# A change to a kernel

A Trainium2 kernel in raw Bass. Each change is traced through the code before it is run; then its result is given, and at the end why.

## The inputs

From the reference program:

~~~python
D_MODEL = 2048
BATCH = 1
SEQ = 256
DEPTH = 1
CHUNK = 64
Q_BLOCK = 128
MLA_HEADS = 16
QK_NOPE = 128
QK_ROPE = 64
V_HEAD = D_MODEL // MLA_HEADS
Q_LORA = 512
KV_LORA = 256
ROPE_THETA = 10000.0
CONV_CH = 1024
CONV_WIDTH = 31
MEM_LEN = 256
MEM_HEADS = 4
MEM_HEAD_DIM = D_MODEL // MEM_HEADS
D_FF = ((-(-8 * D_MODEL // 3)) + 255) // 256 * 256
N_IN = Q_LORA + KV_LORA + QK_ROPE + 2 * CONV_CH + 2 * D_MODEL
EPS = 1e-6
NEG_INF = -1e30
kernel_name = "hybrid_mla_conformer_gated_block"
_drawn_inputs = setup_inputs
def setup_inputs(seed: int = 0) -> dict:
    key = jax.random.key(seed)
    ks = jax.random.split(key, 32)
    f32 = jnp.float32
    L = DEPTH
    def w(k, shape, fan_in):
        return jax.random.normal(k, shape, f32) * (fan_in ** -0.5)
    def gain(k, shape):
        return 1.0 + 0.02 * jax.random.normal(k, shape, f32)
    def bias(k, shape):
        return 0.02 * jax.random.normal(k, shape, f32)
    x = jax.random.normal(ks[0], (BATCH, SEQ, D_MODEL), f32)
    mem = jax.random.normal(ks[1], (BATCH, MEM_LEN, D_MODEL), f32)
    offset = jax.random.randint(ks[2], (BATCH, 1), 0, 4096, dtype=jnp.int32)
    positions = (offset + jnp.arange(SEQ, dtype=jnp.int32)[None, :]).astype(jnp.int32)
    return {
        "x": x,
        "mem": mem,
        "positions": positions,
        "norm_mix": gain(ks[3], (L, D_MODEL)),
        "w_in": w(ks[4], (L, D_MODEL, N_IN), D_MODEL),
        "b_conv_in": bias(ks[5], (L, 2 * CONV_CH)),
        "norm_cq": gain(ks[6], (L, Q_LORA)),
        "w_uq": w(ks[7], (L, Q_LORA, MLA_HEADS * (QK_NOPE + QK_ROPE)), Q_LORA),
        "norm_ckv": gain(ks[8], (L, KV_LORA)),
        "w_ukv": w(ks[9], (L, KV_LORA, MLA_HEADS * (QK_NOPE + V_HEAD)), KV_LORA),
        "w_dw": w(ks[10], (L, CONV_WIDTH, CONV_CH), CONV_WIDTH),
        "b_dw": bias(ks[11], (L, CONV_CH)),
        "ln_conv_g": gain(ks[12], (L, CONV_CH)),
        "ln_conv_b": bias(ks[13], (L, CONV_CH)),
        "w_pw2": w(ks[14], (L, CONV_CH, D_MODEL), CONV_CH),
        "b_pw2": bias(ks[15], (L, D_MODEL)),
        "w_o": w(ks[16], (L, D_MODEL, D_MODEL), D_MODEL),
        "norm_cross": gain(ks[17], (L, D_MODEL)),
        "norm_mem": gain(ks[18], (L, D_MODEL)),
        "w_q_mem": w(ks[19], (L, D_MODEL, D_MODEL), D_MODEL),
        "w_kv_mem": w(ks[20], (L, D_MODEL, 2 * D_MODEL), D_MODEL),
        "w_o_mem": w(ks[21], (L, D_MODEL, D_MODEL), D_MODEL),
        "norm_ffn": gain(ks[22], (L, D_MODEL)),
        "w_gate": w(ks[23], (L, D_MODEL, D_FF), D_MODEL),
        "w_up": w(ks[24], (L, D_MODEL, D_FF), D_MODEL),
        "w_down": w(ks[25], (L, D_FF, D_MODEL), D_FF),
        "norm_final": gain(ks[26], (D_MODEL,)),
    }
def setup_inputs(seed=0):
    import zlib
    import numpy as np
    out = dict(_drawn_inputs(seed))
    spreads = {}
    factors = {'norm_mix': 6.791,
     'b_conv_in': 7.061,
     'norm_cq': 8.0,
     'norm_ckv': 8.0,
     'b_dw': 3.741,
     'ln_conv_g': 6.968,
     'ln_conv_b': 7.746,
     'b_pw2': 4.701,
     'norm_cross': 8.0,
     'norm_mem': 8.0,
     'norm_ffn': 4.021,
     'norm_final': 2.896}
    for name, (base, spread) in spreads.items():
        noise = np.random.default_rng([zlib.crc32(name.encode()), seed]).standard_normal(out[name].shape)
        drawn = base * np.exp(spread * noise) if base else spread * noise
        out[name] = __import__('jax').numpy.asarray(drawn.astype(out[name].dtype))
    for name, factor in factors.items():
        out[name] = (out[name] * factor).astype(out[name].dtype)
    return out
~~~

## The kernel

This version passes the check below. Parts that the changes do not touch are left out, as marked.

~~~python
import math
from contextlib import ExitStack
import numpy as np
import concourse.bass as bass
from concourse import mybir
F32 = mybir.dt.float32
F32R = mybir.dt.float32r
I32 = mybir.dt.int32
ACT = mybir.ActivationFunctionType
ALU = mybir.AluOpType
AX = mybir.AxisListType
ds = bass.ds
P = 128
TOK = 256
NB = TOK // P
D = 2048
DK = D // P
CH = 512
Q_LORA, KV_LORA, ROPE, NOPE, VH = 512, 256, 64, 128, 128
# ... lines 20 to 22 left out
MEM_HEADS = 4
D_FF = 5632
FK = D_FF // P
EPS = 1e-6
MLA_SCALE = float(NOPE + ROPE) ** -0.5
MEM_SCALE = float(D // MEM_HEADS) ** -0.5
NEG = -1e30
HALF = TOK + P
UQ = 2 * (NOPE + ROPE)
# ... lines 32 to 40 stand in the diff
T_A, T_B, T_C = 0, 16, 48
T_E, T_D, T_F = 144, 208, 224
T_G, T_H, T_I, T_J = 256, 288, 320, 496
# ... lines 44 to 51 stand in the diff
VECS = [("norm_mix", 16), ("norm_cross", 16), ("norm_mem", 16), ("norm_ffn", 16),
        ("b_conv_in", 16), ("norm_cq", 4), ("norm_ckv", 2), ("b_dw", 8), ("ln_conv_g", 8), ("ln_conv_b", 8)]
ROW, _n = {}, 0
for _name, _rows in VECS:
    ROW[_name] = _n
    _n += _rows
NVEC = _n
def program(nc, x, memT, positions, vecs, w_in, w_uq, w_ukv, w_dwT, w_pw2, b_pw2, w_o, w_q_mem, w_kv_mem,
# ... lines 60 to 67 left out
    with ctx:
        def sb(stack, name, shape, dt=F32):
            return stack.enter_context(nc.sbuf_tensor(name, shape, dt))
        def sem(name):
            return ctx.enter_context(nc.semaphore(name))
        ident = sb(ctx, "ident", [P, P])
# ... lines 74 to 83 left out
        key_h = row_r
        stage = sb(ctx, "stage", [P, NB, CH])
# ... lines 86 to 94 left out
        ssum = sb(ctx, "ssum", [P, 8, NB])
# ... lines 96 to 100 left out
        negmax = sb(ctx, "negmax", [P, NB, 2])
        rowsum = sb(ctx, "rowsum", [P, NB, 2])
        rowinv = sb(ctx, "rowinv", [P, NB, 2])
# ... lines 104 to 139 left out
        oT = [sb(middle, f"oT{j}", [P, DK, TOK], F32R) for j in range(2)]
        memKT = sb(middle, "memKT", [P, DK, TOK])
        memV = sb(middle, "memV", [P, NB, D])
        probs_m = sb(middle, "probs_m", [P, NB, TOK])
# ... lines 144 to 146 left out
        x_f = [sb(middle, "x_f", [P, 4, TOK])[:, :, :], row_bc[:, 0:4 * TOK].rearrange("p (k t) -> p k t", t=TOK)]
        memqT = [sb(middle, f"memqT{j}", [P, 4, TOK], F32R) for j in range(2)]
        probs_mT = [sb(middle, f"probs_mT{j}", [P, NB, TOK], F32R) for j in range(2)]
        val_h = [sb(middle, f"val_h{j}", [P, NB, CH], F32R) for j in range(2)]
# ... lines 151 to 159 left out
        sc = ctx.enter_context(nc.psum_tensor("sc", [P, 2, CH], F32))
        ov = ctx.enter_context(nc.psum_tensor("ov", [P, CH], F32))
        xt = ctx.enter_context(nc.psum_tensor("xt", [P, CH], F32))
# ... lines 163 to 168 left out
        stage_full = sem("stage_full")
        turned = sem("turned")
# ... lines 171 to 193 left out
        scores_ready, scores_read = sem("scores_ready"), sem("scores_read")
        max_ready, exp_done = sem("max_ready"), sem("exp_done")
        inv_ready = sem("inv_ready")
        probs_turned, probs_out = sem("probs_turned"), sem("probs_out")
        pv_done, gated_step, branch_a = sem("pv_done"), sem("gated_step"), sem("branch_a")
        conv_step = sem("conv_step")
        ln_turned, bn_step, ln_ready, ln_back, silu_ready, convT_hi, convT_lo = (sem(n) for n in
# ... lines 201 to 206 stand in the diff
            ("m_norm", "m_turned", "m_out", "m_pv", "o_hi", "o_done"))
        key_hi, key_lo, val_hi, val_lo, m_out_hi = (sem(n) for n in
            ("key_hi", "key_lo", "val_hi", "val_lo", "m_out_hi"))
        x_new, x_turned, x_gained, x_hi_out, x_lo_out = (sem(n) for n in
            ("x_new", "x_turned", "x_gained", "x_hi_out", "x_lo_out"))
        silu_done, act_turned, act_hi_out, act_lo_out = (sem(n) for n in
            ("silu_done", "act_turned", "act_hi_out", "act_lo_out"))
# ... lines 214 to 217 left out
        def vcol(name, k):
            return vecT[:, ds(k + ROW[name], 1)] if not isinstance(k, int) else \
                vecT[:, ROW[name] + k:ROW[name] + k + 1]
        def cols(start, n):
            return slice(start, start + n) if isinstance(start, int) else ds(start, n)
# ... lines 223 to 230 left out
        def _(sp):
            def tile(base, t, src, kt, n, ahead=0):
# ... lines 233 to 235 left out
                dst = raw[:, s, 0:kt * n].rearrange("p (k n) -> p k n", k=kt)
                sp.dma_start(dst, src).then_inc(raw_full[s], 16)
            def x_piece(lo, hi, done):
                sp.dma_start(xs[:, :, lo:hi], x_v[:, :, lo:hi]).then_inc(done, 16)
# ... lines 240 to 281 left out
            for b in range(NB):
                for c in range(2, 4):
                    at = slice(c * CH, (c + 1) * CH)
# ... lines 285 to 288 left out
        def _(pe):
            mm = nc.tensor.matmul
# ... lines 291 to 317 left out
            def turn_stage(q, fills):
                pe.wait_ge(stage_full, fills)
                for g in range(2):
                    turn_group(q, g, [stage[:, b, (2 * g + k) * P:(2 * g + k + 1) * P]
                                      for k in range(2) for b in range(NB)])
            def operand_ready(q):
                pe.wait_ge(turned_out[0], q + 1)
                pe.wait_ge(turned_out[1], q + 1)
# ... lines 326 to 487 left out
            def tile_products(base, t, pos, n_tiles, lhs, k0, kt, n, chunk):
# ... lines 489 to 491 left out
                for b in range(NB):
                    if first:
                        pe.wait_ge(acc_free[b], chunk)
                    for k in range(kt):
                        hi = lhs[0][:, k0 + k, b * P:(b + 1) * P]
                        lo = lhs[1][:, k0 + k, b * P:(b + 1) * P]
# ... lines 498 to 552 left out
            def pointwise(c, first):
                for t in range(4):
# ... lines 555 to 557 left out
                    if t == 2 and not first:
                        turn_stage(c + (Q_D - 1), 2 * c + 2 * S_D)
            pointwise(0, True)
            with pe.Fori(1, 4) as c:
# ... lines 562 to 565 left out
            def x_operand(t, done, q):
                if t in (0, 2, 4):
                    pe.wait_ge(x_lo_out, done + t // 2 + 1)
                if t == 6:
                    operand_ready(q)
            for t in range(8):
                if t % 2 == 0:
                    operand_ready(Q_D + t // 2)
                products(T_F, t, 8, mixT, 2 * t, 2, CH, C_F)
                if t == 2:
# ... lines 576 to 635 stand in the diff
                x_operand(t, 3, Q_H)
                products(T_I, t, 8, crossT, 2 * t, 2, CH, C_I)
                if t == 1:
                    turn_stage(Q_H, 2 * (S_H + 4))
            for t in range(8):
                products(T_I + 8, t, 8, crossT, 2 * t, 2, CH, C_I + 1)
            with pe.Fori(1, D_FF // CH) as i:
# ... lines 643 to 652 left out
            def last_tiles(base):
                for b in range(NB):
                    for t in range(20, 24):
# ... lines 656 to 659 left out
                        for k in range(kt):
                            hi, lo = (actT[j][:, k0 + k, b * P:(b + 1) * P] for j in range(2))
# ... lines 662 to 676 left out
        def _(act):
            fn = nc.scalar.activation
            def split_hi(base, t, width=TW):
# ... lines 680 to 683 left out
                fn(w_hi[:, s, 0:width], raw[:, s, 0:width], ACT.Copy).then_inc(hi_done, 1)
            def acc_full(b, chunk, last_tile):
                if b == 0:
                    act.wait_ge(acc0_full, chunk + 1)
                else:
                    act.wait_ge(tile_done, last_tile)
            def turned_hi_part(g, count, dst, gain=None, scale=1.0):
                act.wait_ge(turned, count)
                if gain is None:
                    fn(dst[0].rearrange("p k t -> p (k t)"), tp[:, g, :], ACT.Copy, scale=scale)\
                        .then_inc(turned_hi, 1)
                else:
                    for k in range(2):
                        ins = fn(dst[k], tp[:, g, k * TOK:(k + 1) * TOK], ACT.Copy, scale=gain[k])
                    ins.then_inc(turned_hi, 1)
            def sum_squares(n, norm, b, c, src, scale=None):
# ... lines 700 to 702 left out
                fn(junk[:, 0:src.shape[-1]], src, ACT.Square,
                   accum_out=sq[:, norm, b, cols(c, 1)], **kw).then_inc(square_sum, 1)
            tables = [0]
            def load_table(function):
# ... lines 707 to 709 left out
                fn(table_out[:, :], minus_half[:, 0:1], function).then_inc(table_loaded, 1)
# ... lines 711 to 808 left out
            def queries_out(p, q, first):
# ... lines 810 to 812 left out
                fn(qnT[:, :, :].rearrange("p h t -> p (h t)"), tp[:, 0, :], ACT.Copy).then_inc(turned_out[0], 1)
                act.wait_ge(turned, 2 * q + 2)
                fn(qrT[:, :], tp[:, 1, 0:TOK], ACT.Copy).then_inc(turned_out[1], 1)
            def probs_evicted(p, first):
# ... lines 817 to 819 left out
                fn(probsT[:, :, :], sc[:, :, 0:HALF], ACT.Copy).then_inc(probs_out, 1)
            def exponentials(p):
                act.wait_ge(max_ready, 2 * p + 2)
                for h in range(2):
                    for b, (at, keys) in enumerate(((0, P), (P, TOK))):
                        fn(probs[:, h, at:at + keys], probs[:, h, at:at + keys], ACT.Exp,
                           bias=negmax[:, b, h:h + 1], accum_out=rowsum[:, b, h:h + 1]).then_inc(exp_done, 1)
# ... lines 827 to 833 left out
            def operand_hi(g):
                dst, k0 = mem_rows(g)
# ... lines 836 to 838 left out
            def gate_and_pair(i, nth, parity=0, last=False):
                first = nth == 0
                for t in range(12):
# ... lines 842 to 848 left out
                    if t == 9:
                        if not first:
                            act.wait_ge(turned, 2 * i + (2 * Q_C - 1))
                            act.wait_ge(rope_ready, i)
                        for b in range(NB):
                            acc_full(b, i * 3 + (C_C + 1), i * 12 + (T_C + 10))
                            fn(q_tok[:, b, :, :].rearrange("p h d -> p (h d)"), acc[:, b, 0:UQ], ACT.Copy,
                               scale=rfac[:, R_CQ, b:b + 1]).then_inc(q_ready, 1)
                            act.wait_ge(q_ready, 2 * i + (b + 1))
                            act.sem_inc(acc_free[b], 1)
                    if t == 10:
# ... lines 860 to 863 left out
                        for b, dst in enumerate((knT[:, :, :].rearrange("p h t -> p (h t)"),
                                                 v_pair[parity][:, :, :, :].rearrange("p b h d -> p (b h d)"))):
                            acc_full(b, i * 3 + (C_C + 2), i * 12 + (T_C + 12))
                            fn(dst, acc[:, b, :], ACT.Copy).then_inc(kv_ready, 1)
# ... lines 868 to 871 left out
                    if first and t == 2:
                        act.wait_ge(g_ready, 1)
                        sigmoid_turned(1, Q_B)
# ... lines 875 to 879 left out
                    if not first:
                        attention(t, i, nth)
            act.wait_ge(r_ready, R_CKV + 1)
            gate_and_pair(0, 0)
            gate_and_pair(1, 1, 1)
            gate_and_pair(2, 2, 0)
            with act.Fori(1, 3) as j:
# ... lines 887 to 894 stand in the diff
                    act.wait_ge(stage_full, fills + (b + 1))
                    act.sem_inc(acc_free[b], 1)
            def keys_out(c, q):
                for g in range(2):
                    act.wait_ge(turned, 2 * q + (g + 1))
                    fn(memKT[:, cols(c * 4 + 2 * g, 2), :].rearrange("p k t -> p (k t)"), tp[:, g, :], ACT.Copy)\
                        .then_inc(turned_out[g], 1)
            def values_out(c, chunk, last_tile):
                for b in range(NB):
                    acc_full(b, chunk, last_tile)
                    fn(memV[:, b, cols(c * CH, CH)], acc[:, b, :], ACT.Copy, scale=rfac[:, R_MEM, b:b + 1])\
                        .then_inc(acc_free[b], 1)
# ... lines 907 to 913 stand in the diff
                attention(t, PAIRS, PAIRS)
# ... lines 915 to 921 stand in the diff
                    if second and t == 1:
                        probs_evicted(PAIRS - 1, False)
            key_chunk(1, True)
            with act.Fori(2, 4) as c:
                key_chunk(c, False)
            for t in range(8):
                if t == 7:
                    values_out(0, C_E + 4, T_E + 40)
                split_hi(T_E + 32, t + 4)
                if t == 1:
                    keys_out(3, Q_K + 3)
                if t == 3:
                    load_table(ACT.Silu)
                if t == 5:
                    for j in range(CT):
                        if j % 2 == 0:
                            act.wait_ge(ln_back, j // 2 + 1)
                        bank = (sc[:, 0, :], sc[:, 1, :], ov[:, :], xt[:, :])[j // 2]
                        ins = fn(conv[:, j, :], bank[:, (j % 2) * TOK:(j % 2 + 1) * TOK], ACT.Silu,
                                 scale=vcol("ln_conv_g", j), bias=vcol("ln_conv_b", j)).then_inc(silu_ready, 1)
# ... lines 942 to 967 left out
            def x_squares(c, fills, z, norm):
                for b in range(NB):
                    act.wait_ge(stage_full, fills + (b + 1))
                    sum_squares(z + b, norm, b, c, stage[:, b, :])
            def x_part_hi(c, done, gain):
                act.wait_ge(x_turned, done + 1)
                for k in range(4):
                    ins = fn(x_f[done % 2][:, k, :], x_f[done % 2][:, k, :], ACT.Copy, scale=vcol(gain, c * 4 + k))
                ins.then_inc(x_gained, 1)
                act.wait_ge(x_gained, done + 1)
                fn(crossT[0][:, cols(c * 4, 4), :], x_f[done % 2], ACT.Copy).then_inc(x_hi_out, 1)
            def x_update(c, tile0, done, s0, z0, norm, gain):
                for t in range(8):
# ... lines 981 to 983 left out
                    if t == 7:
                        x_squares(c, 2 * c + 2 * s0, 2 * c + z0, norm)
            for t in range(8):
                split_hi(T_F, t + 4)
                if t == 2:
                    merged_hi(3, None, 2 * (Q_D + 3))
                if t == 7:
# ... lines 991 to 1049 stand in the diff
                x_update(c, T_H, 3, S_H, Z_H, R_FFN, "norm_ffn")
            def silu_out(chunk, last_tile, n):
                if not (isinstance(n, int) and n == 0):
                    act.wait_ge(stage_full, 2 * n + 2 * S_I)
                for b in range(NB):
                    acc_full(b, chunk, last_tile)
                    fn(silu_g[:, b, :], acc[:, b, :], ACT.Silu, scale=rfac[:, R_FFN, b:b + 1])\
# ... lines 1057 to 1059 left out
            def act_hi(n):
                act.wait_ge(act_turned, n + 1)
                fn(actT[0][:, cols(n * 4, 4), :], act_f[:, :, :], ACT.Copy).then_inc(act_hi_out, 1)
# ... lines 1063 to 1090 left out
            for b in range(NB):
# ... lines 1092 to 1095 left out
                for c in range(2):
                    at = slice(c * CH, (c + 1) * CH)
                    fn(xs[:, b, at], xs[:, b, at], ACT.Copy, scale=rfac[:, R_FIN, b:b + 1]).then_inc(y_left, 1)
# ... lines 1099 to 1101 left out
        def _(dve):
            V = nc.vector
            def split_lo(base, t, width=TW):
                s = t % RING
                dve.wait_ge(hi_done, base + (t + 1))
                V.tensor_tensor(w_lo[:, s, 0:width], raw[:, s, 0:width], w_hi[:, s, 0:width].bitcast(F32),
                                ALU.subtract).then_inc(lo_done, 1)
            def acc_full(b, chunk, last_tile):
                if b == 0:
                    dve.wait_ge(acc0_full, chunk + 1)
                else:
                    dve.wait_ge(tile_done, last_tile)
            def turned_lo_part(g, count, dst, gain=None, scale=1.0):
                dve.wait_ge(turned_hi, count)
                if gain is None:
                    V.scalar_tensor_tensor(out=dst[1][0].rearrange("p k t -> p (k t)"), in0=tp[:, g, :], scalar=scale,
                                           in1=dst[0][0].rearrange("p k t -> p (k t)").bitcast(F32),
                                           op0=ALU.mult, op1=ALU.subtract).then_inc(turned_out[g], 1)
                else:
                    for k in range(2):
                        ins = V.scalar_tensor_tensor(out=dst[1][k], in0=tp[:, g, k * TOK:(k + 1) * TOK],
                                                     scalar=gain[k], in1=dst[0][k].bitcast(F32),
                                                     op0=ALU.mult, op1=ALU.subtract)
                    ins.then_inc(turned_out[g], 1)
# ... lines 1126 to 1365 left out
            def merge(c, chunk, before):
                for b in range(NB):
                    dve.wait_ge(acc_free[b], chunk + 1)
                    V.scalar_tensor_tensor(out=stage[:, b, :], in0=gates[:, b, cols(c * CH + D, CH)], scalar=1.0,
                                           in1=stage[:, b, :], op0=ALU.add, op1=ALU.mult).then_inc(pw_step, 1)
                for b in range(NB):
                    dve.wait_ge(pw_step, before + (b + 1))
                    V.tensor_tensor(stage[:, b, :], stage[:, b, :], gates[:, b, cols(c * CH, CH)], ALU.add)\
                        .then_inc(stage_full, 1)
# ... lines 1375 to 1400 left out
            def x_turn(t, done, fills):
                if t == 0:
                    dve.wait_ge(stage_full, fills)
                    if done >= 2:
                        dve.wait_ge(x_lo_out, done - 1)
                for n in range((0, 3, 6, 9, 12, 14, 16, 16)[t], (3, 6, 9, 12, 14, 16, 16, 16)[t]):
                    i, j = n // 4, n % 4
                    src = stage[32 * i:32 * i + 32, :, :].rearrange("p b (k c) -> p b k c", c=P)
                    dst = x_f[done % 2][32 * j:32 * j + 32, :, :].rearrange("p k (b t) -> p b k t", b=NB)
# ... lines 1410 to 1412 left out
            def new_x(b, c, chunk, last_tile, fills, free=None, turns=None, copied=None, squared=None):
                if free is not None:
                    dve.wait_ge(turned, free)
                if turns is not None:
                    dve.wait_ge(x_turned, turns)
                if copied is not None:
                    dve.wait_ge(x_new, copied)
                    dve.wait_ge(square_sum, squared)
                acc_full(b, chunk, last_tile)
                V.tensor_tensor(stage[:, b, :], acc[:, b, :], xs[:, b, cols(c * CH, CH)], ALU.add)\
                    .then_inc(stage_full, 1)
                dve.wait_ge(stage_full, fills + (b + 1))
                dve.sem_inc(acc_free[b], 1)
            dve.wait_ge(x_back, 64)
            for t in range(8):
                for b in range(NB) if t == 6 else ():
                    new_x(b, 0, C_F, T_F + 8, 2 * S_F, 2 * (Q_D + 4))
                split_lo(T_F, t + 4)
                if t == 2:
                    merged_lo(3, H_D + 6)
            for c in range(1, 4):
                for t in range(8):
                    for b in range(NB) if t == 6 else ():
                        new_x(b, c, c + C_F, c * 8 + (T_F + 8), 2 * c + 2 * S_F, turns=c,
# ... lines 1437 to 1503 stand in the diff
                        new_x(b, c, c + C_H, c * 8 + (T_H + 8), 2 * c + 2 * S_H, turns=c + 3,
                              copied=c + 4, squared=2 * c + Z_H)
                    split_lo(c * 8 + T_H, t + 4)
                    x_turn(t, c + 2, 2 * c + 2 * S_H)
            def gated_up(b, n, chunk, last_tile):
                if isinstance(n, int) and n == 0:
                    dve.wait_ge(turned, 2 * (Q_H + 1))
                dve.wait_ge(silu_done, 2 * n + (b + 1))
                acc_full(b, chunk, last_tile)
                V.scalar_tensor_tensor(out=stage[:, b, :], in0=acc[:, b, :], scalar=rfac[:, R_FFN, b:b + 1],
                                       in1=silu_g[:, b, :], op0=ALU.mult, op1=ALU.mult).then_inc(stage_full, 1)
                dve.wait_ge(stage_full, 2 * n + (2 * S_I + b + 1))
                dve.sem_inc(acc_free[b], 1)
            def act_turn(t, n):
                if t == 0:
                    dve.wait_ge(stage_full, 2 * n + (2 * S_I + 2))
                if t < 8:
                    for i, j in ((2 * t // 4, 2 * t % 4), ((2 * t + 1) // 4, (2 * t + 1) % 4)):
                        src = stage[32 * i:32 * i + 32, :, :].rearrange("p b (k c) -> p b k c", c=P)
                        dst = act_f[32 * j:32 * j + 32, :, :].rearrange("p k (b t) -> p b k t", b=NB)
# ... lines 1524 to 1526 left out
                if t == 10:
                    dve.wait_ge(act_hi_out, n + 1)
                    V.tensor_tensor(actT[1][:, cols(n * 4, 4), :], act_f[:, :, :],
                                    actT[0][:, cols(n * 4, 4), :].bitcast(F32), ALU.subtract).then_inc(act_lo_out, 1)
# ... lines 1531 to 1564 left out
            for b in range(NB):
# ... lines 1566 to 1569 left out
                V.tensor_reduce(ssum[:, R_FIN, b:b + 1], sq[:, R_FIN, b, :], AX.X, ALU.add).then_inc(sums_step, 1)
# ... lines 1571 to 1739 left out
~~~

## The check

Each version is built for the chip and then run in the instruction-level simulator with its race detector on. The run must end, and the outputs must be finite and agree with the reference within bounds. A version can fail by a data race, a semaphore race, a deadlock, NaN or inf, wrong values, a read of memory that it has not written, or a refusal by the build. The simulator fills memory that was never written with NaN and refuses most reads of bytes that still belong to an earlier tile.

## Change 1, to the kernel above

~~~diff
--- before.py
+++ after.py
@@ -32,9 +32,6 @@
 RING = 4
 TW = 1024
 EARLY_TAPS = 20
-HEAD_PE = {0: (0,), 2: (1,), 5: (3,), 6: (4,)}
-HEAD_ACT = {0: (0,), 2: (1,), 5: (3,), 6: (4,)}
-HEAD_DVE = {0: (0,), 2: (1,), 3: (2,), 5: (3,), 6: (4,)}
 COL_KV = Q_LORA
 COL_U = Q_LORA + KV_LORA + ROPE
 COL_G = COL_U + 2 * CONV_CH
@@ -44,8 +41,8 @@
 T_END = 592
 C_A, C_B, C_C, C_E, C_D, C_F, C_G, C_H, C_I, C_J = 0, 2, 6, 30, 38, 42, 46, 50, 54, 76
 Q_X, Q_CQ, Q_CKV, Q_B, Q_C, Q_LAST = 0, 4, 5, 6, 7, 14
-Q_K, Q_D, Q_F, Q_G, Q_H = 15, 19, 23, 24, 28
-H_X, H_CQ, H_CKV, H_D, H_F, H_G, H_H = 0, 8, 10, 11, 19, 21, 29
+Q_K, Q_D, Q_F, Q_G, Q_H = 15, 19, 23, 24, 26
+H_X, H_CQ, H_CKV, H_D, H_F, H_G, H_H = 0, 8, 10, 11, 19, 21, 25
 S_A, S_B, S_K, S_D, S_F, S_G, S_H, S_I = 0, 2, 6, 10, 14, 18, 22, 26
 Z_X, Z_CQ, Z_CKV, Z_F, Z_H, Z_J = 0, 8, 10, 12, 20, 28
 R_X, R_CQ, R_CKV, R_MEM, R_LN, R_CROSS, R_FFN, R_FIN = range(8)
@@ -201,6 +198,7 @@
             ("ln_turned", "bn_step", "ln_ready", "ln_back", "silu_ready", "convT_hi", "convT_lo"))
         pw_step = sem("pw_step")
         memv_ready = sem("memv_ready")
+        mq_turned, mq_hi, mq_lo = sem("mq_turned"), sem("mq_hi"), sem("mq_lo")
         m_scores, m_max0, m_max, m_exp, m_inv = (sem(n) for n in
             ("m_scores", "m_max0", "m_max", "m_exp", "m_inv"))
         m_norm, m_turned, m_out, m_pv, o_hi, o_done = (sem(n) for n in
@@ -576,60 +574,80 @@
                     turn_stage(Q_D + 3, 2 * (S_D + 4))
             with pe.Fori(1, 4) as c:
                 x_update(c, T_F, C_F, mixT)
-            def mem_attention(t, h, q):
-                if t == 0:
-                    turn_stage(q, 2 * h + 2 * (S_G + 1))
-                if t == 1:
-                    operand_ready(q)
-                    if not (isinstance(h, int) and h == 0):
-                        pe.wait_ge(m_exp, 2 * h)
-                    pe.wait_ge(key_lo, h + 1)
+            def mem_queries(h):
+                turn_stage(Q_G + h - 2, 2 * (S_G + h + 1))
+            def mem_scores(h):
+                if h < 2:
+                    pe.wait_ge(mq_lo, h + 1)
+                else:
+                    operand_ready(Q_G + h - 2)
+                if h > 0:
+                    pe.wait_ge(m_exp, 2 * h)
+                pe.wait_ge(key_lo, h + 1)
+                for b in range(NB):
+                    for k in range(4):
+                        o = sc[:, 0, b * TOK:(b + 1) * TOK]
+                        hi, lo = (memqT[j][:, k, b * P:(b + 1) * P] for j in range(2))
+                        mm(o, lo, key_h[0][:, k, :], start=k == 0, stop=False)
+                        mm(o, hi, key_h[1][:, k, :], start=False, stop=False)
+                        ins = mm(o, hi, key_h[0][:, k, :], start=False, stop=k == 3)
+                ins.then_inc(m_scores, 1)
+            def mem_probs_turn(h):
+                pe.wait_ge(m_norm, 2 * h + 2)
+                if h > 0:
+                    pe.wait_ge(m_out, h)
+                for kb in range(2):
                     for b in range(NB):
-                        for k in range(4):
-                            o = sc[:, 0, b * TOK:(b + 1) * TOK]
-                            hi, lo = (memqT[j][:, k, b * P:(b + 1) * P] for j in range(2))
-                            mm(o, lo, key_h[0][:, k, :], start=k == 0, stop=False)
-                            mm(o, hi, key_h[1][:, k, :], start=False, stop=False)
-                            ins = mm(o, hi, key_h[0][:, k, :], start=False, stop=k == 3)
-                    ins.then_inc(m_scores, 1)
-                if t == 3:
-                    pe.wait_ge(m_norm, 2 * h + 2)
-                    if not (isinstance(h, int) and h == 0):
-                        pe.wait_ge(m_out, h)
-                    for kb in range(2):
-                        for b in range(NB):
-                            ins = turn(sc[:, 1, (2 * kb + b) * P:(2 * kb + b + 1) * P],
-                                       probs_m[:, b, kb * P:(kb + 1) * P], ident[:, :])
-                    ins.then_inc(m_turned, 1)
-                if t == 4:
-                    pe.wait_ge(m_out, h + 1)
-                    if not (isinstance(h, int) and h == 0):
-                        pe.wait_ge(o_done, 2 * h)
-                    pe.wait_ge(val_lo, h + 1)
-                    for g, bank in enumerate((ov, xt)):
-                        for m in range(2):
-                            for kb in range(2):
-                                o = bank[:, m * TOK:(m + 1) * TOK]
-                                at = slice((2 * g + m) * P, (2 * g + m + 1) * P)
-                                mm(o, val_h[1][:, kb, at], probs_mT[0][:, kb, :], start=kb == 0, stop=False)
-                                mm(o, val_h[0][:, kb, at], probs_mT[1][:, kb, :], start=False, stop=False)
-                                ins = mm(o, val_h[0][:, kb, at], probs_mT[0][:, kb, :], start=False, stop=kb == 1)
-                        ins.then_inc(m_pv, 1)
+                        ins = turn(sc[:, 1, (2 * kb + b) * P:(2 * kb + b + 1) * P],
+                                   probs_m[:, b, kb * P:(kb + 1) * P], ident[:, :])
+                ins.then_inc(m_turned, 1)
+            def mem_values(h):
+                pe.wait_ge(m_out, h + 1)
+                if h > 0:
+                    pe.wait_ge(o_done, 2 * h)
+                pe.wait_ge(val_lo, h + 1)
+                for g, bank in enumerate((ov, xt)):
+                    for m in range(2):
+                        for kb in range(2):
+                            o = bank[:, m * TOK:(m + 1) * TOK]
+                            at = slice((2 * g + m) * P, (2 * g + m + 1) * P)
+                            mm(o, val_h[1][:, kb, at], probs_mT[0][:, kb, :], start=kb == 0, stop=False)
+                            mm(o, val_h[0][:, kb, at], probs_mT[1][:, kb, :], start=False, stop=False)
+                            ins = mm(o, val_h[0][:, kb, at], probs_mT[0][:, kb, :], start=False, stop=kb == 1)
+                    ins.then_inc(m_pv, 1)
             for t in range(8):
                 x_operand(t, 0, Q_F)
                 products(T_G, t, 8, crossT, 2 * t, 2, CH, C_G)
                 if t == 1:
                     turn_stage(Q_F, 2 * (S_F + 4))
-            with pe.Fori(1, 4) as c:
+            for c in range(1, 4):
                 for t in range(8):
                     products(c * 8 + T_G, t, 8, crossT, 2 * t, 2, CH, c + C_G)
-                    for step in HEAD_PE.get(t, ()):
-                        mem_attention(step, c - 1, c + (Q_G - 1))
+                    if c == 3 and t == 0:
+                        mem_queries(2)
+                    if c > 1 and t == 1:
+                        mem_scores(c - 2)
+                    if c > 1 and t == 4:
+                        mem_probs_turn(c - 2)
+                        if c == 3:
+                            mem_scores(2)
+                    if c > 1 and t == 5:
+                        mem_values(c - 2)
+                    if c == 3 and t == 7:
+                        mem_probs_turn(2)
             for t in range(8):
                 if t % 2 == 0:
                     pe.wait_ge(o_done, t + 2)
                 products(T_H, t, 8, oT, 2 * t, 2, CH, C_H)
-                mem_attention(t, 3, Q_G + 3)
+                if t == 0:
+                    mem_queries(3)
+                    mem_values(2)
+                if t == 1:
+                    mem_scores(3)
+                if t == 3:
+                    mem_probs_turn(3)
+                if t == 4:
+                    mem_values(3)
             with pe.Fori(1, 4) as c:
                 x_update(c, T_H, C_H, oT)
             for t in range(8):
@@ -887,8 +905,8 @@
                 gate_and_pair(act.snap(j * 2 + 1), 3, 1)
                 gate_and_pair(act.snap(j * 2 + 2), 4, 0)
             gate_and_pair(PAIRS - 1, PAIRS - 1, 1, last=True)
-            def to_stage(chunk, last_tile, fills, before, norm):
-                act.wait_ge(turned, before)
+            def to_stage(chunk, last_tile, fills, read, before, norm):
+                act.wait_ge(read, before)
                 for b in range(NB):
                     acc_full(b, chunk, last_tile)
                     fn(stage[:, b, :], acc[:, b, :], ACT.Copy, scale=rfac[:, norm, b:b + 1]).then_inc(stage_full, 1)
@@ -907,7 +925,7 @@
             for t in range(8):
                 if t == 7:
                     act.wait_ge(r_ready, R_MEM + 1)
-                    to_stage(C_E, T_E + 8, 2 * S_K, 2 * (Q_B + 1), R_MEM)
+                    to_stage(C_E, T_E + 8, 2 * S_K, turned, 2 * (Q_B + 1), R_MEM)
                 split_hi(T_E, t + 4)
                 if t < 5:
                     operand_hi(t + 3)
@@ -915,7 +933,7 @@
             def key_chunk(c, second):
                 for t in range(8):
                     if t == 7:
-                        to_stage(c + C_E, c * 8 + (T_E + 8), 2 * c + 2 * S_K, 2 * c + 2 * Q_K, R_MEM)
+                        to_stage(c + C_E, c * 8 + (T_E + 8), 2 * c + 2 * S_K, turned, 2 * c + 2 * Q_K, R_MEM)
                     split_hi(c * 8 + T_E, t + 4)
                     if t == 1:
                         keys_out(c - 1, c + (Q_K - 1))
@@ -991,59 +1009,95 @@
                     x_squares(0, 2 * S_F, Z_F, R_CROSS)
             for c in range(1, 4):
                 x_update(c, T_F, 0, S_F, Z_F, R_CROSS, "norm_cross")
-            def mem_attention(t, h, q):
-                if t == 0:
+            def mem_queries_hi(h):
+                if h > 0:
+                    act.wait_ge(m_scores, h)
+                if h < 2:
+                    act.wait_ge(mq_turned, h + 1)
+                    fn(memqT[0][:, :, :], x_f[0], ACT.Copy).then_inc(mq_hi, 1)
+                else:
                     for g in range(2):
-                        if g == 0 and not (isinstance(h, int) and h == 0):
-                            act.wait_ge(m_scores, h)
-                        turned_hi_part(g, 2 * q + (g + 1), [memqT[0][:, 2 * g:2 * g + 2, :]])
-                if t == 1:
-                    act.wait_ge(m_max, h + 1)
-                    if not (isinstance(h, int) and h == 0):
-                        act.wait_ge(m_turned, h)
-                        act.wait_ge(m_inv, h)
-                    for b in range(NB):
-                        fn(probs_m[:, b, :], sc[:, 0, b * TOK:(b + 1) * TOK], ACT.Exp, scale=MEM_SCALE,
-                           bias=negmax[:, b, 0:1], accum_out=rowsum[:, b, 0:1]).then_inc(m_exp, 1)
-                if t == 3:
-                    act.wait_ge(m_turned, h + 1)
-                    if not (isinstance(h, int) and h == 0):
-                        act.wait_ge(m_pv, 2 * h)
-                    fn(probs_mT[0][:, :, :].rearrange("p k t -> p (k t)"), sc[:, 1, :], ACT.Copy).then_inc(m_out_hi, 1)
-                if t == 4:
-                    for g, bank in enumerate((ov, xt)):
-                        act.wait_ge(m_pv, 2 * h + (g + 1))
-                        fn(oT[0][:, cols(h * 4 + 2 * g, 2), :].rearrange("p k t -> p (k t)"), bank[:, :], ACT.Copy)\
-                            .then_inc(o_hi, 1)
-            def head_hi(t, h):
-                if t == 5:
-                    if not (isinstance(h, int) and h == 0):
-                        act.wait_ge(m_scores, h)
-                    fn(key_h[0][:, :, :], memKT[:, cols(h * 4, 4), :], ACT.Copy).then_inc(key_hi, 1)
-                if t == 6:
-                    if not (isinstance(h, int) and h == 0):
-                        act.wait_ge(m_pv, 2 * h)
-                    fn(val_h[0][:, :, :], memV[:, :, cols(h * CH, CH)], ACT.Copy).then_inc(val_hi, 1)
+                        turned_hi_part(g, 2 * (Q_G + h - 2) + (g + 1), [memqT[0][:, 2 * g:2 * g + 2, :]])
+            def mem_exp(h):
+                act.wait_ge(m_max, h + 1)
+                if h > 0:
+                    act.wait_ge(m_turned, h)
+                    act.wait_ge(m_inv, h)
+                for b in range(NB):
+                    fn(probs_m[:, b, :], sc[:, 0, b * TOK:(b + 1) * TOK], ACT.Exp, scale=MEM_SCALE,
+                       bias=negmax[:, b, 0:1], accum_out=rowsum[:, b, 0:1]).then_inc(m_exp, 1)
+            def mem_probs_hi(h):
+                act.wait_ge(m_turned, h + 1)
+                if h > 0:
+                    act.wait_ge(m_pv, 2 * h)
+                fn(probs_mT[0][:, :, :].rearrange("p k t -> p (k t)"), sc[:, 1, :], ACT.Copy).then_inc(m_out_hi, 1)
+            def mem_out_hi(h):
+                for g, bank in enumerate((ov, xt)):
+                    act.wait_ge(m_pv, 2 * h + (g + 1))
+                    fn(oT[0][:, h * 4 + 2 * g:h * 4 + 2 * g + 2, :].rearrange("p k t -> p (k t)"), bank[:, :], ACT.Copy)\
+                        .then_inc(o_hi, 1)
+            def keys_hi(h):
+                if h > 0:
+                    act.wait_ge(m_scores, h)
+                fn(key_h[0][:, :, :], memKT[:, h * 4:h * 4 + 4, :], ACT.Copy).then_inc(key_hi, 1)
+            def values_hi(h):
+                if h > 0:
+                    act.wait_ge(m_pv, 2 * h)
+                fn(val_h[0][:, :, :], memV[:, :, h * CH:(h + 1) * CH], ACT.Copy).then_inc(val_hi, 1)
             for t in range(8):
                 if t == 7:
                     act.wait_ge(x_new, 4)
                     act.wait_ge(r_ready, R_CROSS + 1)
-                    to_stage(C_G, T_G + 8, 2 * S_G, 2 * (Q_F + 1), R_CROSS)
+                    to_stage(C_G, T_G + 8, 2 * S_G, turned, 2 * (Q_F + 1), R_CROSS)
                 split_hi(T_G, t + 4)
-                head_hi(t, 0)
+                if t == 5:
+                    keys_hi(0)
+                if t == 6:
+                    values_hi(0)
                 if t == 1:
                     new_x_hi(3, crossT, "norm_cross", 2 * Q_F)
-            with act.Fori(1, 4) as c:
+            for c in range(1, 4):
                 for t in range(8):
                     if t == 7:
-                        to_stage(c + C_G, c * 8 + (T_G + 8), 2 * c + 2 * S_G, 2 * c + 2 * Q_G, R_CROSS)
+                        to_stage(c + C_G, c * 8 + (T_G + 8), 2 * c + 2 * S_G,
+                                 *((mq_turned, c) if c < 3 else (turned, 2 * (Q_G + 1))), R_CROSS)
                     split_hi(c * 8 + T_G, t + 4)
-                    for step in HEAD_ACT.get(t, ()):
-                        mem_attention(step, c - 1, c + (Q_G - 1))
-                    head_hi(t, c)
-            for t in range(8):
+                    if c == 3 and t == 1:
+                        mem_exp(1)
+                        mem_queries_hi(2)
+                    if c == 2 and t == 1:
+                        mem_exp(0)
+                    if c > 1 and t == 2:
+                        keys_hi(c - 1)
+                    if c > 1 and t == 4:
+                        mem_probs_hi(c - 2)
+                        if c == 3:
+                            mem_exp(2)
+                    if c > 1 and t == 5:
+                        mem_out_hi(c - 2)
+                    if c < 3 and t == 6:
+                        mem_queries_hi(c - 1)
+                    if c == 3 and t == 6:
+                        keys_hi(3)
+                    if c == 2 and t == 7:
+                        values_hi(1)
+                    if c == 3 and t == 5:
+                        values_hi(2)
+            for t in range(8):
+                if t == 0:
+                    mem_probs_hi(2)
                 split_hi(T_H, t + 4)
-                mem_attention(t, 3, Q_G + 3)
+                if t == 0:
+                    mem_queries_hi(3)
+                    mem_out_hi(2)
+                if t == 1:
+                    mem_exp(3)
+                if t == 2:
+                    values_hi(3)
+                if t == 3:
+                    mem_probs_hi(3)
+                if t == 4:
+                    mem_out_hi(3)
                 if t == 7:
                     x_squares(0, 2 * S_H, Z_H, R_FFN)
             for c in range(1, 4):
@@ -1437,67 +1491,116 @@
                               copied=c, squared=2 * c + Z_F)
                     split_lo(c * 8 + T_F, t + 4)
                     x_turn(t, c - 1, 2 * c + 2 * S_F)
-            def mem_attention(t, h, q):
+            def mem_query_turns(t, h):
                 if t == 0:
+                    dve.wait_ge(stage_full, 2 * (S_G + h + 1))
+                    dve.wait_ge(x_lo_out, 3)
+                for n in range((0, 3, 6, 9, 12, 14, 16, 16)[t], (3, 6, 9, 12, 14, 16, 16, 16)[t]):
+                    i, j = n // 4, n % 4
+                    src = stage[32 * i:32 * i + 32, :, :].rearrange("p b (k c) -> p b k c", c=P)
+                    dst = x_f[0][32 * j:32 * j + 32, :, :].rearrange("p k (b t) -> p b k t", b=NB)
+                    ins = V.transpose(dst[:, :, :, 32 * i:32 * i + 32], src[:, :, :, 32 * j:32 * j + 32])
+                if t == 5:
+                    ins.then_inc(mq_turned, 1)
+            def mem_queries_lo(h):
+                if h < 2:
+                    dve.wait_ge(mq_hi, h + 1)
+                    V.tensor_tensor(memqT[1][:, :, :], x_f[0], memqT[0][:, :, :].bitcast(F32), ALU.subtract)\
+                        .then_inc(mq_lo, 1)
+                else:
+                    dve.wait_ge(m_scores, h)
                     for g in range(2):
-                        if g == 0 and not (isinstance(h, int) and h == 0):
-                            dve.wait_ge(m_scores, h)
-                        turned_lo_part(g, 2 * h + (H_G + g + 1), [[memqT[j][:, 2 * g:2 * g + 2, :]] for j in range(2)])
-                if t == 1:
-                    dve.wait_ge(m_scores, h + 1)
-                    if not (isinstance(h, int) and h == 0):
-                        dve.wait_ge(m_exp, 2 * h)
-                    V.tensor_reduce(ssum[:, R_LN, :], sc[:, 0, :].rearrange("p (b k) -> p b k", b=NB), AX.X,
-                                    ALU.max, negate=True).then_inc(m_max0, 1)
-                    dve.wait_ge(m_max0, h + 1)
-                    V.tensor_scalar(negmax[:, :, 0], ssum[:, R_LN, :], MEM_SCALE, None, ALU.mult).then_inc(m_max, 1)
-                if t == 2:
-                    dve.wait_ge(m_exp, 2 * h + 2)
-                    V.reciprocal(rowinv[:, :, 0], rowsum[:, :, 0]).then_inc(m_inv, 1)
-                    dve.wait_ge(m_inv, h + 1)
-                    for b in range(NB):
-                        V.tensor_scalar(probs_m[:, b, :], probs_m[:, b, :], rowinv[:, b, 0:1], None, ALU.mult)\
-                            .then_inc(m_norm, 1)
-                if t == 3:
-                    dve.wait_ge(m_out_hi, h + 1)
-                    hi, lo = (probs_mT[j][:, :, :].rearrange("p k t -> p (k t)") for j in range(2))
-                    V.tensor_tensor(lo, sc[:, 1, :], hi.bitcast(F32), ALU.subtract).then_inc(m_out, 1)
-                if t == 4:
-                    for g, bank in enumerate((ov, xt)):
-                        dve.wait_ge(o_hi, 2 * h + (g + 1))
-                        hi, lo = (oT[j][:, cols(h * 4 + 2 * g, 2), :].rearrange("p k t -> p (k t)") for j in range(2))
-                        V.tensor_tensor(lo, bank[:, :], hi.bitcast(F32), ALU.subtract).then_inc(o_done, 1)
-            def head_lo(t, h):
-                if t == 5:
-                    dve.wait_ge(key_hi, h + 1)
-                    V.tensor_tensor(key_h[1][:, :, :], memKT[:, cols(h * 4, 4), :], key_h[0][:, :, :].bitcast(F32),
-                                    ALU.subtract).then_inc(key_lo, 1)
-                if t == 6:
-                    dve.wait_ge(val_hi, h + 1)
-                    V.tensor_tensor(val_h[1][:, :, :], memV[:, :, cols(h * CH, CH)], val_h[0][:, :, :].bitcast(F32),
-                                    ALU.subtract).then_inc(val_lo, 1)
+                        turned_lo_part(g, 2 * (h - 2) + (H_G + g + 1), [[memqT[j][:, 2 * g:2 * g + 2, :]] for j in range(2)])
+            def mem_max(h):
+                dve.wait_ge(m_scores, h + 1)
+                if h > 0:
+                    dve.wait_ge(m_exp, 2 * h)
+                V.tensor_reduce(ssum[:, R_LN, :], sc[:, 0, :].rearrange("p (b k) -> p b k", b=NB), AX.X,
+                                ALU.max, negate=True).then_inc(m_max0, 1)
+                dve.wait_ge(m_max0, h + 1)
+                V.tensor_scalar(negmax[:, :, 0], ssum[:, R_LN, :], MEM_SCALE, None, ALU.mult).then_inc(m_max, 1)
+            def mem_norm(h):
+                dve.wait_ge(m_exp, 2 * h + 2)
+                V.reciprocal(rowinv[:, :, 0], rowsum[:, :, 0]).then_inc(m_inv, 1)
+                dve.wait_ge(m_inv, h + 1)
+                for b in range(NB):
+                    V.tensor_scalar(probs_m[:, b, :], probs_m[:, b, :], rowinv[:, b, 0:1], None, ALU.mult)\
+                        .then_inc(m_norm, 1)
+            def mem_probs_lo(h):
+                dve.wait_ge(m_out_hi, h + 1)
+                hi, lo = (probs_mT[j][:, :, :].rearrange("p k t -> p (k t)") for j in range(2))
+                V.tensor_tensor(lo, sc[:, 1, :], hi.bitcast(F32), ALU.subtract).then_inc(m_out, 1)
+            def mem_out_lo(h):
+                for g, bank in enumerate((ov, xt)):
+                    dve.wait_ge(o_hi, 2 * h + (g + 1))
+                    hi, lo = (oT[j][:, h * 4 + 2 * g:h * 4 + 2 * g + 2, :].rearrange("p k t -> p (k t)") for j in range(2))
+                    V.tensor_tensor(lo, bank[:, :], hi.bitcast(F32), ALU.subtract).then_inc(o_done, 1)
+            def keys_lo(h):
+                dve.wait_ge(key_hi, h + 1)
+                V.tensor_tensor(key_h[1][:, :, :], memKT[:, h * 4:h * 4 + 4, :], key_h[0][:, :, :].bitcast(F32),
+                                ALU.subtract).then_inc(key_lo, 1)
+            def values_lo(h):
+                dve.wait_ge(val_hi, h + 1)
+                V.tensor_tensor(val_h[1][:, :, :], memV[:, :, h * CH:(h + 1) * CH], val_h[0][:, :, :].bitcast(F32),
+                                ALU.subtract).then_inc(val_lo, 1)
             for t in range(8):
                 if t == 0:
                     mean_square(R_CROSS, D, 4, Z_F + 8)
                 split_lo(T_G, t + 4)
-                head_lo(t, 0)
+                if t == 5:
+                    keys_lo(0)
+                if t == 6:
+                    values_lo(0)
                 if t == 1:
                     new_x_lo(3, "norm_cross", H_F)
-            with dve.Fori(1, 4) as c:
+            for c in range(1, 4):
                 for t in range(8):
                     split_lo(c * 8 + T_G, t + 4)
-                    for step in HEAD_DVE.get(t, ()):
-                        mem_attention(step, c - 1, c + (Q_G - 1))
-                    head_lo(t, c)
+                    if c == 3 and t == 1:
+                        mem_max(1)
+                        mem_queries_lo(2)
+                    if c == 2 and t == 1:
+                        mem_max(0)
+                    if c > 1 and t == 2:
+                        keys_lo(c - 1)
+                    if c > 1 and t == 3:
+                        mem_norm(c - 2)
+                    if c > 1 and t == 4:
+                        mem_probs_lo(c - 2)
+                        if c == 3:
+                            mem_max(2)
+                    if c < 3:
+                        mem_query_turns(t, c - 1)
+                    if c > 1 and t == 5:
+                        mem_out_lo(c - 2)
+                        if c == 3:
+                            mem_norm(2)
+                            values_lo(2)
+                    if c < 3 and t == 6:
+                        mem_queries_lo(c - 1)
+                    if c == 3 and t == 6:
+                        keys_lo(3)
+                    if c == 2 and t == 7:
+                        values_lo(1)
             dve.wait_ge(x_new, 4)
             for t in range(8):
                 for b in range(NB) if t == 6 else ():
-                    new_x(b, 0, C_H, T_H + 8, 2 * S_H, 2 * (Q_G + 4))
-                if t in (0, 2):
-                    mem_attention(t, 3, Q_G + 3)
+                    new_x(b, 0, C_H, T_H + 8, 2 * S_H, 2 * (Q_G + 2))
+                if t == 0:
+                    mem_probs_lo(2)
+                    mem_queries_lo(3)
                 split_lo(T_H, t + 4)
-                if t not in (0, 2):
-                    mem_attention(t, 3, Q_G + 3)
+                if t == 0:
+                    mem_out_lo(2)
+                if t == 1:
+                    mem_max(3)
+                if t == 2:
+                    mem_norm(3)
+                    values_lo(3)
+                if t == 3:
+                    mem_probs_lo(3)
+                if t == 4:
+                    mem_out_lo(3)
             for c in range(1, 4):
                 for t in range(8):
                     for b in range(NB) if t == 6 else ():
~~~

### Trace

1. Hunks in order.
 - Head: removes the HEAD_* tables; Q_H 28→26, H_H 29→25.
 - Semaphores: adds mq_turned, mq_hi and mq_lo.
 - PE: mem_attention is split into mem_queries, mem_scores, mem_probs_turn and mem_values; G's Fori becomes a Python loop. Banks are sc[:,0], sc[:,1], ov, xt and tp.
 - ACT: to_stage gains `read`; the head steps are split, and x_f[0] is copied to memqT[0] for heads 0 and 1.
 - DVE: 32×32 transposes of stage into x_f[0] for heads 0 and 1; the head steps are split; the `new_x` free count becomes 2*(Q_G+2).

2. Constants. PE turns stage only for heads 2 and 3, with q = Q_G+h-2 = 24 and 25. `turned` then reaches 52 = 2*26, so Q_H = 26 continues the sequence. turned_hi gains two per head from H_G = 21: mem_queries_lo(2) waits 22 and 23, mem_queries_lo(3) waits 24 and 25, and H_H = 25 follows. `new_x(..., 2 * (Q_G + 2))` waits 52, which is PE's last group for head 3.

3. Stage reuse. Chunk 0 fills 37 and 38. DVE at c=1, t=0 waits `2*(S_G+h+1)` = 38, reads stage through t=5, and increments mq_turned to 1. ACT at c=1, t=7 waits mq_turned ≥ 1 before filling 39 and 40. DVE at c=2 waits 40, and ACT's chunk 2 waits mq_turned ≥ 2, filling 41 and 42. PE at c=3, t=0 waits 2*(18+3) = 42, and ACT's chunk 3 waits turned ≥ 50, which is exactly q=24's two groups. PE's mem_queries(3) waits 44. Every overwrite follows its reader.

4. x_f[0]. Could DVE overwrite an x chunk still in use? F's x_turn uses done = 0, 1, 2, so x_f[0] was last used with done=2, and `dve.wait_ge(x_lo_out, 3)` covers it. Could that wait stall? PE's x_operand waits x_lo_out up to 3 at t=4 of G chunk 0, and stage_full 38 needs that chunk's products, so the count is already there. Head 1's transposes overwrite what mem_queries_lo(0) read earlier on DVE; that instruction waited mq_hi ≥ 1, so ACT's read had ended. DVE starts an instruction after the previous one drains, by the Trainium skill's Vector page, so the read precedes the write. In H, done=4 reuses x_f[0] after mem_queries_lo(1), which waited mq_hi ≥ 2.

5. Read after write on x_f[0]. The last transpose (n=15, table entry 14..16 at t=5) carries `mq_turned`; ACT's copy waits for it, and DVE's subtraction waits on ACT's mq_hi. At t=6 and 7 the range is empty and `ins` is untouched. The transposes use the x_turn views, giving [p, k, (b t)], the memqT layout. Rows were already scaled by rfac in to_stage, and no gain is applied, as turned_hi_part with no gain did. x_f[0] is fp32 [P,4,TOK], a legal operand for both engines.

6. memqT. ACT's mem_queries_hi(h) waits m_scores ≥ h, so PE has read both halves of head h-1. It also overwrites memqT[0], which DVE read for lo(h-1): scores(h-1) had waited mq_lo ≥ h, or operand_ready for head 2, so that read is ordered. memqT[1] for head 1 is ordered by mq_hi ≥ 2, for heads 2 and 3 by `dve.wait_ge(m_scores, h)`.

7. Other head buffers. key_h: keys_hi(h) waits m_scores ≥ h, keys_lo follows key_hi, scores waits key_lo ≥ h+1. val_h: values_hi(h) waits m_pv ≥ 2h. probs_m: exp(h) waits m_turned ≥ h. rowsum waits m_inv ≥ h. negmax waits m_exp ≥ 2h. probs_mT waits m_pv ≥ 2h.

8. PSUM banks, which the skill's PSUM page requires two engines never to touch at once. sc[:,0]: scores(h) waits m_exp ≥ 2h, whose exp followed the max through m_max. sc[:,1]: probs_turn(h) waits m_out ≥ h, and ACT's read precedes DVE's through m_out_hi. ov and xt: values(h) waits o_done ≥ 2h, with DVE behind o_hi. scores(2) directly after probs_turn(1) writes the other bank. The tp bank's re-entry waits in turn_group are left out, but q remains consecutive.

9. Deadlock, c=1 and c=2. DVE c=1 finishes its turns at t=5; ACT's hi(0) comes after its split at t=6, and DVE lo(0) follows. PE scores(0) at c=2, t=1 needs mq_lo 1 and key_lo 1, both from earlier. DVE's max(0) and ACT's exp(0) are at t=1, norm at t=3, PE's turn at t=4 (m_norm 2), probs hi and lo at t=4, values at t=5 (m_out 1, val_lo 1). ACT hi(1) at t=6 waits mq_turned 2 from DVE t=5; nothing in that DVE stretch waits on ACT past t=5. values_hi(1) at t=7 needs m_pv 2, already given.

10. Deadlock, c=3. PE queries(2) needs stage_full 42 from ACT c=2, t=7. scores(1) at t=1 needs mq_lo 2, m_exp 2, key_lo 2. ACT exp(1), then hi(2) (m_scores 2, turned 49 and 50); DVE max(1) before lo(2) releases exp(1) first. At t=4 PE does probs_turn(1) (m_norm 4, m_out 1), then scores(2): m_exp 4, key_lo 3, operand_ready(24). ACT probs_hi(1), exp(2) and DVE probs_lo(1), max(2) interlock forwards. values(1) at t=5: m_out 2, o_done 2, val_lo 2. values_hi(2) after out_hi(1) has m_pv 4. keys_hi(3) at t=6 has m_scores 3. probs_turn(2) at t=7 needs m_norm 6, from DVE t=5.

11. Deadlock, H. Can DVE's mem_queries_lo(3), placed before its split of tile T_H+4, hold up PE? It waits turned_hi 24 and 25, from ACT after split_hi(T_H, 4). That split needs product T_H+0, whose weights DVE split at c=3, t=4, and o_done 2, already reached. PE then turns head 3 before values(2), whose m_out 3 comes from probs_lo(2), ahead of lo(3) on DVE. No cycle. Product t=2 needs o_done 4 (DVE c=3, t=5), t=4 needs 6 (DVE H t=0), t=6 needs 8 (DVE H t=4). Each covers the oT rows read: 2t of at most 4 per head. scores(3) at t=1 has m_exp 6 and key_lo 4; probs_turn(3) at t=3 has m_norm 8 from t=2; values_hi(3) at t=2 has m_pv 6 from PE t=0.

12. Semaphore order and forms. Each mq_* semaphore has one incrementing engine and is never cleared. The unrolled loops pass plain integers to helpers that already take them in F and T_H. SP's stream of tiles is unaffected. No SBUF is added.

13. Weighing. Removed waits (operand_ready for heads 0 and 1, turned 2*c+2*Q_G) are replaced by mq_lo and mq_turned. The riskiest new access is the transpose into x_f[0], closed by the x_lo_out wait and, for head 1, by mq_hi. No fault is found in the printed lines; the residual risk lies in omitted helpers. Forecast: it passes.

Verdict before the run: it passes the check (chance of passing: 87 in 100).

### Result

The version failed with a data race.

~~~text
RaceCondition: Single-core race (core 0)
WRITE(x_f) without proper synchronization with prior op READ(x_f) which is DVE instruction #828, but this WRITE is only synchronized with DVE instructions through #826.
Prior Instruction I-10692 : DVE TensorTensor wait:S[mq_hi]>=1 out=[dt.float32r@memqT1_set:[[1024, 128], [1, 1024]]] in=[dt.float32@x_f_set:[[1024, 128], [1, 1024]], dt.float32@memqT0_set:[[1024, 128], [1, 1024]]] op=AluOpType.subtract  update:S[mq_lo]++1
Current Instruction I-10699 : DVE StreamTranspose wait:S[x_lo_out]>=3 out=[dt.float32@x_f_set:[[1024, 32], [128, 2], [256, 4], [1, 32]]] in=[dt.float32@stage_set:[[1024, 32], [128, 8], [1, 32]]] 
~~~

## Trying a fix

The message sets DVE #828, the subtraction of `mem_queries_lo(0)` (wait mq_hi>=1, update mq_lo), against a later DVE transpose writing `x_f`, whose waits reach DVE only through #826. That write is the first of `mem_query_turns(0, 1)` at c=2, t=0. Its waits, stage_full 40 and x_lo_out 3, do not cover #828's completion. Step 4 named this pair but took the pipeline drain as order; the Trainium skill's Vector page calls it a start-to-start gap, not a fence. The change's reuse of `x_f[0]` set it off. Head 1 needs mq_lo >= 1 before its first transpose. Head 0 is covered by x_lo_out 3. H's done=4 follows `mem_max(1)`, whose m_scores 2 comes from PE behind mq_lo 2, so neither needs a wait.

~~~diff
--- before.py
+++ after.py
@@ -1496,4 +1496,6 @@
                     dve.wait_ge(stage_full, 2 * (S_G + h + 1))
                     dve.wait_ge(x_lo_out, 3)
+                    if h > 0:
+                        dve.wait_ge(mq_lo, h)
                 for n in range((0, 3, 6, 9, 12, 14, 16, 16)[t], (3, 6, 9, 12, 14, 16, 16, 16)[t]):
                     i, j = n // 4, n % 4
~~~

`mem_queries_lo(0)` raises mq_lo to 1 at c=1, t=6, before DVE reaches c=2, so the wait is satisfied by earlier work and cannot deadlock. It orders the read of all of `x_f[0]` before every head 1 transpose. The second mq_lo increment follows this wait in DVE order and also PE's wait for 1, through m_scores and mq_hi. The remaining risk is a second race or a count in omitted helpers that this stop hid. It probably passes. Chance of passing: 88 in 100.

The patched version passed the check.

The run confirms the cure: `dve.wait_ge(mq_lo, h)`, with h=1, orders head 0's subtraction before all of head 1's transposes, and no second fault shows. The patched version was not run on a chip. Two `split_lo` calls stand between that subtraction and the transposes. That `x_lo_out` 3 covers head 0 rests on left-out lines, where that semaphore is incremented; the passing run agrees with it. The head split and the unrolled loops stay. No other printed place needs the same wait.

## Why change 1 failed

The rule comes from the race detector: a write must be synchronized with the prior read of the same buffer, even when both are DVE instructions. Before the change the heads did not use `x_f`, and `x_turn` waited `x_lo_out` ≥ `done - 1` before it reused a slot.

Chip harm is unclear. The stale data that the Trainium skill's VectorE page reports was measured on a read after a write; the pair here is the reverse, a write after a read, and neither version was run on a chip.

The trace in hindsight. Step 4 reached the exact pair and closed it wrongly: "DVE starts an instruction after the previous one drains, by the Trainium skill's Vector page, so the read precedes the write." Queue order was taken as synchronization, although the same page says that a next instruction that is not held starts earlier. The printed code also waits on semaphores between DVE neighbours: `dve.wait_ge(m_max0, h + 1)` and `dve.wait_ge(m_inv, h + 1)`. Listing the waits before the head 1 transposes would have shown that the first to carry `mq_lo` is `m_scores` 1 in `mem_max(0)`, at t=1, after three transposes.

Step 4's reason for the H reuse is also wrong. `mq_hi` ≥ 2 precedes the subtraction and does not show that it finished; `mem_max(1)` orders that reuse.

Step 13 repeats the false closure with "for head 1, by mq_hi": that wait orders ACT's read, not DVE's.

To carry over. When a buffer gains a second user on one engine, find for each overwrite a wait that follows the completion of the last read, the engine's own reads included, for which an explicit drain between read and overwrite serves too. A wait that stands before that read, or one that comes a step after the overwrite, does not count.
